# A change to a kernel

A Trainium2 kernel in Tile. Each change is traced through the code before it is run; then its result is given, and at the end why.

## The inputs

From the reference program:

~~~python
D_MODEL = 1024
BATCH = 1
SEQ = 512
DEPTH = 1
HGRN_KDIM = 128
HGRN_VDIM = 128
HGRN_HEADS = D_MODEL // HGRN_KDIM
HGRN_WIDTH = HGRN_HEADS * HGRN_KDIM
GLA_CHUNK = 64
SG_CHUNK = 128
SG_GROUP_CH = 128
SG_GROUPS = D_MODEL // SG_GROUP_CH
SG_WIDTH = SG_GROUPS * SG_GROUP_CH
IN_SPLITS = (HGRN_WIDTH, HGRN_WIDTH, HGRN_WIDTH, HGRN_WIDTH, HGRN_WIDTH,
             SG_WIDTH, SG_WIDTH, SG_WIDTH, D_MODEL, D_MODEL)
IN_WIDTH = 5 * HGRN_WIDTH + 3 * SG_WIDTH + 2 * D_MODEL
RMS_EPS = 1e-6
LN_EPS = 1e-5
LB_FLOOR = 1e-20
DEPTH_2 = 2
GRID_W = 64
CTX_LEN = 256
N_MIXERS = 2
BLK = 128
WINDOW = 128
ROPE_BASE = 10000.0
EPS = 1e-6
NEG_INF = -1e30
A_HEADS = 16
A_KV_HEADS = 4
A_GROUP = A_HEADS // A_KV_HEADS
A_HEAD_DIM = 64
A_WIDTH = A_HEADS * A_HEAD_DIM
A_KV_WIDTH = A_KV_HEADS * A_HEAD_DIM
A_IN = A_WIDTH + 2 * A_KV_WIDTH + A_WIDTH
B_HEADS = 16
B_NOPE = 64
B_ROPE = 32
B_V = 64
B_Q_RANK = 256
B_KV_RANK = 128
B_WIDTH = B_HEADS * B_V
_drawn_inputs = setup_inputs
def setup_inputs(seed=0):
    out = dict(first_inputs(seed))
    for name, value in second_inputs(seed + 1).items():
        if name != "x":
            out[name + "_2"] = value
    return out
def setup_inputs(seed=0):
    import zlib
    import numpy as np
    out = dict(_drawn_inputs(seed))
    spreads = {}
    factors = {'gnorm_w': 3.68,
     'ln_w': 5.623,
     'ln_b': 8.0,
     'b_s': 3.073,
     'norm_g_0_2': 8.0,
     'ada_b_0_2': 3.962,
     'a_sinks_0_2': 8.0,
     'norm_g_1_2': 8.0,
     'ada_b_1_2': 5.299,
     'b_q_norm_1_2': 8.0,
     'b_kv_norm_1_2': 8.0}
    for name, (base, spread) in spreads.items():
        noise = np.random.default_rng([zlib.crc32(name.encode()), seed]).standard_normal(out[name].shape)
        drawn = base * np.exp(spread * noise) if base else spread * noise
        out[name] = __import__('jax').numpy.asarray(drawn.astype(out[name].dtype))
    for name, factor in factors.items():
        out[name] = (out[name] * factor).astype(out[name].dtype)
    return out
~~~

## The kernel

This version passes the check below. Parts that the changes do not touch are left out, as marked.

~~~python
from contextlib import ExitStack
from functools import partial
import numpy as np
import concourse.bacc as bacc
import concourse.bass as bass
import concourse.tile as tile
from concourse import mybir
from concourse.bass_utils import run_bass_kernel_spmd
F32 = mybir.dt.float32
F32R = mybir.dt.float32r
U8 = mybir.dt.uint8
AF = mybir.ActivationFunctionType
ALU = mybir.AluOpType
AX = mybir.AxisListType
PSUM = bass.MemoryType.PSUM
P = 128
D = 1024
T = 512
C = 256
KD = D // P
NPG = 24
GW = 256
EPS = 1e-6
POOL = 4
FA, FB, FC, FD, FE = 2.0, 2.0, 1.0, 3.0, 4.0
LOW = 400
def view(t, off, dims):
    return bass.AP(tensor=t.tensor, offset=t.offset + off, ap=[list(t.ap[0])] + [list(d) for d in dims])
def advance(gen, cost):
    while cost > 0:
        c = next(gen, None)
        if c is None:
            return
        cost -= c
def run(gen):
    for _ in gen:
        pass
def f32(ap):
    return ap.bitcast(F32)
class Feat:
    def __init__(self, k, n, w, dt=F32, name="f", page=None):
        self.per = 1024 // w
        self.w = w
        self.pages = [(page or k.page)([P, min(self.per, n - i), w], dt, name) for i in range(0, n, self.per)]
    def __getitem__(self, i):
        return self.pages[i // self.per][:, i % self.per, :]
class Split:
    def __init__(self, k, n, w, name, page=None):
        self.n = n
        ph, pl = page if isinstance(page, tuple) else (page, page)
        self.h = Feat(k, n, w, F32R, name + "h", ph)
        self.l = Feat(k, n, w, F32R, name + "l", pl)
    def cols(self, a, b):
        return [(self.h[i][:, a:b], self.l[i][:, a:b]) for i in range(self.n)]
    def all(self):
        return [(self.h[i], self.l[i]) for i in range(self.n)]
class Gran:
    def __init__(self, h, l):
        self.h, self.l = h, l
        self.n, self.w = h.shape[1], h.shape[-1]
    def cols(self, a, b):
        return [(self.h[:, i, a:b], self.l[:, i, a:b]) for i in range(self.n)]
    def all(self):
        return self.cols(0, self.w)
class K:
    def __init__(self, ctx, tc, A):
        self.tc, self.nc, self.A = tc, tc.nc, A
        e = ctx.enter_context
        self.uid = 0
        self.later, self.tick, self.fills = [], 0, None
        self.const = e(tc.tile_pool(name="const", bufs=1))
        self.wp = e(tc.tile_pool(name="wp", bufs=1))
        self.sm = e(tc.tile_pool(name="sm", bufs=4))
        self.page = self.pages(e(tc.tile_pool(name="pg", bufs=NPG)), "pg", NPG)
        self.dram = e(tc.tile_pool(name="dram", bufs=1, space=bass.MemoryType.DRAM))
        self.psg = e(tc.tile_pool(name="psg", bufs=2, space=PSUM))
        self.pst = e(tc.tile_pool(name="pst", bufs=2, space=PSUM))
        self.wide, self.turn = False, {"g": 0, "t": 0}
        self.ident = self.cload("ident", [P, P])
        self.identr = self.const.tile([P, P], F32R, name="identr")
        self.nc.vector.tensor_copy(self.identr, self.ident)
        self.nhalf = self.const.tile([P, 4], F32, name="nhalf")
        self.nc.gpsimd.memset(self.nhalf, -0.5)
    def unit(self, *fs):
        self.tick += 1
        due = [x for x in self.later if x[0] <= self.tick]
        self.later = [x for x in self.later if x[0] > self.tick]
        for _, f in due:
            f()
        self.later += [(self.tick + 1 + i, f) for i, f in enumerate(fs)]
        if self.fills and self.tick > self.wait:
            gen, left, units = self.fills
            due = left / max(units, 1)
            while due > 0 and self.fills:
                c = next(gen, None)
                if c is None:
                    self.fills = None
                else:
                    due, left = due - c, left - c
                    self.fills = (gen, max(left, 0.0), units - 1)
    def flush(self):
        while self.later:
            self.unit()
    def filling(self, gen, cost, units, wait=0):
        self.filled()
        self.wait = self.tick + wait
        self.fills = (gen, cost, units)
    def filled(self):
        if self.fills:
            run(self.fills[0])
        self.fills = None
    def n(self, s):
        self.uid += 1
        return f"{s}_{self.uid}"
    def cload(self, name, shape, dt=F32):
        t = self.const.tile(shape, dt, name="c_" + name)
        self.nc.sync.dma_start(t, self.A[name])
        return t
    def scratch(self, n, w, name, dt=F32):
        return self.dram.tile([n, P, w], dt, name=name)
    def load(self, src, nt, name="x"):
        out = []
        for t in range(nt):
            x = self.page([P, D], F32, name)
            self.nc.sync.dma_start(x, src[t])
            out.append(x)
        return out
    def pages(self, pool, tag, bufs):
        return lambda shape, dt=F32, name="pg": pool.tile(shape, dt, tag=tag, name=self.n(name), bufs=bufs)
    def small(self, n, name):
        return self.sm.tile([P, n], F32, tag=f"{name}{n}", name=self.n(name))
    def bload(self, src, n, name):
        t = self.page([P, n], F32, name)
        self.nc.sync.dma_start(t, src.partition_broadcast(P))
        return t
    def bank(self, pool, tag):
        self.turn[tag] += 1
        if self.wide and self.turn[tag] % 2:
            return self.psa.tile([P, 1024], F32, tag="sc", name=self.n("px"))[:, 0:512]
        return pool.tile([P, 512], F32, tag=tag, name=self.n("ps" + tag))
    def ps(self):
        return self.bank(self.psg, "g")
    def pt(self):
        return self.bank(self.pst, "t")
    def raw(self, src):
        t = self.wp.tile(list(src.shape), F32, tag="raw", name=self.n("raw"), bufs=3)
        self.nc.sync.dma_start(t, src)
        return t
    def granule(self, src):
        nc = self.nc
        shape = list(src.shape)
        h = self.wp.tile(shape, F32R, tag="wh", name=self.n("wh"), bufs=2)
        l = self.wp.tile(shape, F32R, tag="wl", name=self.n("wl"), bufs=2)
        step = max(1024 // shape[2], 1) if len(shape) == 3 else shape[1]
        for a in range(0, shape[1], step):
            b = min(a + step, shape[1])
            m = b - (b - a) * POOL // 8
            raw = self.raw(src[:, a:b])
            nc.scalar.copy(h[:, a:b], raw)
            if m < b:
                nc.gpsimd.tensor_tensor(l[:, m:b], raw[:, m - a:], f32(h[:, m:b]), op=ALU.subtract)
            nc.vector.tensor_tensor(l[:, a:m], raw[:, :m - a], f32(h[:, a:m]), op=ALU.subtract)
        return Gran(h, l)
    def split(self, h, l, x):
        self.nc.scalar.copy(h, x)
        self.nc.vector.tensor_tensor(l, x, f32(h), op=ALU.subtract)
    def evac_split(self, h, l, ps, scale=None):
        nc = self.nc
        if scale is None:
            nc.scalar.copy(h, ps)
            nc.vector.tensor_tensor(l, ps, f32(h), op=ALU.subtract)
        else:
            nc.scalar.activation(h, ps, AF.Copy, scale=scale)
            nc.vector.scalar_tensor_tensor(l, ps, scale, f32(h), op0=ALU.mult, op1=ALU.subtract)
    def mm3(self, ps, lhs, rhs):
        run(self.mm3y(ps, lhs, rhs))
    def mm3y(self, ps, lhs, rhs):
        n = len(lhs)
        w = ps.free_size() / 2400
        for i in range(n):
            (a, b), (c, d) = lhs[i], rhs[i]
            for j, (x, y) in enumerate(((a, c), (a, d), (b, c))):
                self.nc.tensor.matmul(ps, x, y, start=i == 0 and j == 0, stop=i == n - 1 and j == 2)
            if i < n - 1:
                yield 3 * w
    def tm_halves(self, act, w, nt, fn):
        for h in range(2):
            gs = [self.granule(w[2 * h + i]) for i in range(2)]
            for t in range(nt):
                for i in range(2):
                    ps = self.ps()[:, 0:GW]
                    self.mm3(ps, act.cols(t * P, (t + 1) * P), gs[i].all())
                    fn(t, slice((2 * h + i) * GW, (2 * h + i + 1) * GW), ps)
    def rsqrt(self, ss, n, scale, eps):
        nc = self.nc
        m = self.small(n, "rs")
        nc.vector.tensor_scalar(m, ss, scale, eps, op0=ALU.mult, op1=ALU.add)
        r = self.small(n, "rr")
        nc.gpsimd.tensor_tensor(r, m, self.nhalf[:, 0:n], op=ALU.pow)
        return r
    def rms(self, x, page):
        n = x.shape[1]
        ss = self.small(1, "ss")
        junk = page([P, n], F32, "junk")
        self.nc.scalar.activation(junk, x, AF.Square, accum_out=ss)
        return self.rsqrt(ss, 1, 1.0 / n, EPS)
    def transpose_split(self, y, name, scale=None, page=None):
        nt = len(y)
        o = Split(self, KD, nt * P, name, page)
        for kd in range(KD):
            ps = self.pt()
            for t in range(nt):
                self.nc.tensor.transpose(ps[:, t * P:(t + 1) * P], y[t][:, kd * P:(kd + 1) * P], self.ident)
            self.evac_split(o.h[kd], o.l[kd], ps[:, 0:nt * P], scale and scale(kd))
        return o
    def normed(self, xn, junk):
        for x in xn:
            r = self.rms(x, junk)
            self.nc.vector.tensor_scalar(x, x, r, None, op0=ALU.mult)
    def modulate(self, xn, g1, sh, name, junk, tmps):
        self.normed(xn, junk)
        o = Split(self, KD, len(xn) * P, name)
        run(self.turned(o, xn, g1, sh, tmps))
        return o
    def turned(self, o, xn, g1, sh, tmps):
        nc = self.nc
        nt = len(xn)
        w = nt * P
        for kd in range(KD):
            ps = self.pt()
            for t in range(nt):
                nc.tensor.transpose(ps[:, t * P:(t + 1) * P], xn[t][:, kd * P:(kd + 1) * P], self.ident)
            a, b = g1[:, kd:kd + 1], sh[:, kd:kd + 1]
            nc.scalar.activation(o.h[kd], ps[:, 0:w], AF.Identity, bias=b, scale=a)
            tmp = tmps([P, w], F32, "mtmp")
            nc.vector.scalar_tensor_tensor(tmp, ps[:, 0:w], a, f32(o.h[kd]), op0=ALU.mult, op1=ALU.subtract)
            nc.vector.tensor_scalar(o.l[kd], tmp, b, None, op0=ALU.add)
            yield 0.11 * nt
def first_block(k, top, ctx):
    tc, nc, A = k.tc, k.nc, k.A
    c = k.const
    normw = k.cload("norm_w", [P, KD])
    xt = k.load(A["x"], 4)
    for x in xt:
        r = k.rms(x, k.page)
        nc.vector.tensor_scalar(x, x, r, None, op0=ALU.mult)
    hT = k.transpose_split(xt, "hT", lambda kd: normw[:, kd:kd + 1])
    lbr = k.cload("lower_bounds", [P, 16])
    oml = c.tile([P, 16], F32, name="oml")
    lbm = c.tile([P, 16], F32, name="lbm")
    lb, mx, rc, p0 = (k.small(16, "lb" + s) for s in "abcd")
    nc.vector.tensor_tensor(mx, lbr, lbr, op=ALU.max)
    nc.vector.tensor_tensor(lb, lbr, mx, op=ALU.subtract)
    nc.scalar.activation(lb, lb, AF.Exp)
    nc.vector.reciprocal(rc, lb)
    nc.vector.tensor_tensor(p0, lb, rc, op=ALU.mult)
    nc.vector.tensor_tensor(p0, p0, p0, op=ALU.subtract)
    nc.vector.tensor_scalar(oml, p0, -1.0, 1.0, op0=ALU.mult, op1=ALU.add)
    nc.vector.tensor_scalar(lbm, p0, 1e-20, None, op0=ALU.max)
    mf = k.page([P, 7, P], F32, "mf")
    nc.sync.dma_start(mf, A["lvl_masks"])
    gnw = k.cload("gnorm_w", [P, 1])
    bs = k.cload("b_s", [P, 8])
    W = A["w_in"]
    def tm_group(off, fn):
        for t2 in range(4):
            g = k.granule(W[off + t2])
            for t in range(4):
                ps = k.ps()[:, 0:GW]
                k.mm3(ps, hT.cols(t * P, (t + 1) * P), g.all())
                fn(t, slice(t2 * GW, (t2 + 1) * GW), ps)
    def fm(g, j):
        ps = k.ps()
        k.mm3(ps, g.cols(j * P, (j + 1) * P), hT.all())
        return ps
    ya = [k.page([P, D], F32, "ya") for _ in range(4)]
    def ga_evac(t, cs, ps):
        sg = k.sm.tile([P, GW], F32, tag="sg", name=k.n("sg"), bufs=2)
        nc.scalar.activation(sg, ps, AF.Sigmoid)
        nc.vector.tensor_tensor(ya[t][:, cs], ps, sg, op=ALU.mult)
    tm_group(16, ga_evac)
    with tc.tile_pool(name="gl", bufs=1) as glp, tc.tile_pool(name="psl", bufs=3, space=PSUM) as psl, tc.tile_pool(name="psad", bufs=1, space=PSUM) as k.psad:
        masks = glp.tile([P, 7, P], U8, name="masks")
        nc.vector.tensor_copy(masks, mf)
        glpage, glp2 = k.pages(glp, "gl", 6), k.pages(glp, "gl2", 6)
        for pr in range(4):
# ... lines 287 to 310 left out
            V = glp2([P, 4, GW], F32, "V")
# ... lines 312 to 317 left out
    k.psa = top.enter_context(tc.tile_pool(name="psa", bufs=2, space=PSUM))
# ... lines 319 to 322 left out
    ugb = [k.page([P, D], F32, "ugb") for _ in range(4)]
    tm_group(20, lambda t, cs, ps: nc.scalar.activation(ugb[t][:, cs], ps, AF.Gelu_apprx_tanh))
    v = [k.page([P, D], F32, "v") for _ in range(4)]
    tm_group(24, lambda t, cs, ps: nc.scalar.activation(v[t][:, cs], ps, AF.Gelu_apprx_tanh))
    sgp = ctx.enter_context(tc.tile_pool(name="sgp", bufs=1, reuse_waits="tile"))
    page = k.pages(sgp, "sg", 12)
# ... lines 329 to 337 left out
    for t in range(4):
# ... lines 339 to 343 left out
        r = k.rsqrt(mv[:, 1:2], 1, 1.0, 1e-5)
        nc.vector.tensor_scalar(v[t], v[t], mv[:, 0:1], r, op0=ALU.subtract, op1=ALU.mult)
        nc.vector.tensor_tensor(v[t], v[t], lnw, op=ALU.mult)
        nc.vector.tensor_tensor(v[t], v[t], lnb, op=ALU.add)
        for i in range(4):
            k.split(vh[i][:, t, :], vl[i][:, t, :], v[t][:, i * GW:(i + 1) * GW])
    def gb_evac(t, cs, ps):
        sg = k.sm.tile([P, GW], F32, tag="sg", name=k.n("sg"), bufs=2)
        u = ugb[t][:, cs]
        nc.scalar.activation(sg, ps, AF.Sigmoid)
        nc.vector.tensor_tensor(u, ps, u, op=ALU.mult)
        nc.vector.tensor_tensor(u, u, sg, op=ALU.mult)
    def gate(s, off):
        for t2 in range(4):
            g = k.granule(W[off + t2])
            for j in range(2):
                nc.scalar.activation(s[2 * t2 + j], fm(g, j), AF.Sigmoid)
    def proj(s, w, yT):
        for t2 in range(4):
            g = k.granule(A[w][t2])
            for j in range(2):
                ps = k.ps()
                k.mm3(ps, g.cols(j * P, (j + 1) * P), yT.all())
                m = s[2 * t2 + j]
                nc.vector.tensor_tensor(m, ps, m, op=ALU.mult)
    k.wide = True
    tm_group(28, gb_evac)
    sma = Feat(k, KD, T, F32, "sma")
    gate(sma, 32)
    proj(sma, "w_proj_a", yaT)
    for g in range(8):
        cs = slice(g * P, (g + 1) * P)
        ps = k.pt()
        half = slice(g % 2 * P, (g % 2 + 1) * P)
        k.mm3(ps.rearrange("p (n c) -> p n c", n=4), [(wsh[:, g, :], wsl[:, g, :])], [(vh[g // 2][:, :, half], vl[g // 2][:, :, half])])
        for n in range(4):
            nc.vector.scalar_tensor_tensor(ugb[n][:, cs], ps[:, n * P:(n + 1) * P], bs[:, g:g + 1], ugb[n][:, cs], op0=ALU.add, op1=ALU.mult)
    ybT = k.transpose_split(ugb, "ybT", None, (page, k.page))
    smb = Feat(k, KD, T, F32, "smb", page)
    gate(smb, 36)
    cx = k.load(A["ctx_2"], 2, "ctx")
    k.hcT = k.modulate(cx, *k.a0["c"], "hcT", page, page)
    proj(smb, "w_proj_b", ybT)
    mT = Split(k, KD, T, "mT")
    for kd in range(KD):
        nc.vector.tensor_tensor(sma[kd], sma[kd], smb[kd], op=ALU.add)
        k.split(mT.h[kd], mT.l[kd], sma[kd])
    x2 = k.load(A["x"], 4, "x2")
    fnw = k.bload(A["final_norm_w"], D, "fnw")
    def evac(t, cs, ps):
        xx = x2[t][:, cs]
        nc.vector.tensor_tensor(xx, ps, xx, op=ALU.add)
    k.tm_halves(mT, A["w_out"], 4, evac)
# ... lines 397 to 402 left out
def gla_head(k, psl, page, hd, j, F, Kp, QK, V, masks, ya):
    nc = k.nc
    Qr, KDg = QK[:, 0, :], QK[:, 1, :]
    Q = page([P, 2, T], F32, "Q")
    MKp = page([P, 2, T], F32, "MK")
    Ff = F.rearrange("p a t -> p (a t)")
    Ts, off = [view(QK, 0, [(256, 2), (1, 256)])], 0
    for lv in range(1, 7):
        nt = T >> (lv + 1)
        if lv == 6:
            off = 1024 - 2 * nt
        Ts.append(view(Ff, off, [(nt, 2), (1, nt)]))
        off += 2 * nt
    A_sb = KDg.rearrange("p (c t) -> p c t", c=4)
    S = MKp.rearrange("p a t -> p (a t)")[:, 0:768].rearrange("p (d c v) -> p d c v", d=2, c=3)
    KTs = [Ff[:, 384 * d:384 * d + 384].rearrange("p (c t) -> p c t", c=3) for d in range(2)]
    nc.vector.tensor_tensor(KDg, Kp[:, 0, :], Kp[:, 1, :], op=ALU.add)
    nc.vector.tensor_tensor(Q, F, view(Qr, 0, [(0, 2), (1, T)]), op=ALU.mult)
    def level(lhs, rhs):
        ps = psl.tile([P, 512], F32, tag="lv", name=k.n("lv"))
        for c in range(4):
            nc.tensor.matmul(ps[:, c * P:(c + 1) * P], lhs[:, c * P:(c + 1) * P], rhs(c), start=True, stop=True)
        return ps.rearrange("p (c t) -> p c t", c=4)
    nc.scalar.copy(A_sb, level(KDg, lambda c: Qr[:, c * P:(c + 1) * P]))
    Tp, nT = F, T
    for lv in range(7):
        B = 1 << lv
        n = T // (2 * B)
        MK = MKp[:, lv % 2, :]
        nc.gpsimd.tensor_copy(view(MK, 0, [(2 * B, n), (B, 2), (1, B)]), view(Kp, 0, [(2 * B, n), (B + T, 2), (1, B)]))
        ps = level(MK, lambda c: view(Q, T + c * P, [(2 * B, 64 // B), (B - T, 2), (1, B)]))
        nc.vector.copy_predicated(A_sb, view(masks, lv * P, [(0, 4), (1, P)]), ps)
        kr = view(Kp, 0, [(T + B, 2), (2 * B, n), (1, B)])
        nc.vector.tensor_tensor(kr, kr, view(Tp, 1, [(nT - 1, 2), (2, n), (0, B)]), op=ALU.mult)
        qr = view(Q, B, [(T - B, 2), (2 * B, n), (1, B)])
        nc.vector.tensor_tensor(qr, qr, view(Tp, 0, [(nT + 1, 2), (2, n), (0, B)]), op=ALU.mult)
        nc.vector.tensor_tensor(Ts[lv], view(Tp, 0, [(nT, 2), (2, n)]), view(Tp, 1, [(nT, 2), (2, n)]), op=ALU.mult)
        Tp, nT = Ts[lv], n
    for d in range(2):
        order = [0, 1, 2] if d == 0 else [3, 2, 1]
        ps = k.pt()
        for i, c in enumerate(order):
# ... lines 445 to 447 left out
        for i, c in enumerate(order):
            nc.tensor.matmul(ps[:, i * P:(i + 1) * P], KTs[d][:, i, :], V[:, c, j * P:(j + 1) * P], start=True, stop=True)
        nc.scalar.copy(S[:, d, 0, :], ps[:, 0:P])
        for i in (1, 2):
# ... lines 452 to 468 left out
class Ada:
    def __init__(self, k):
        self.k, nc = k, k.nc
        cin = k.cload("c_pair", [P, KD, 2])
        self.cs = k.const.tile([P, KD, 32], F32, name="cs")
        nc.gpsimd.memset(self.cs, 0.0)
        th = k.small(16, "th")
        nc.scalar.activation(th, cin.rearrange("p a b -> p (a b)"), AF.Tanh, scale=0.5)
        nc.vector.tensor_scalar(th, th, 0.5, 0.5, op0=ALU.mult, op1=ALU.add)
        nc.vector.tensor_tensor(self.cs[:, :, 0:2], th.rearrange("p (a b) -> p a b", b=2), cin, op=ALU.mult)
        self.at = 0
        self.rows = [k.const.tile([P, 3, GW], F32, name=f"arow{i}") for i in range(2)]
    def step(self, n):
        k, nc = self.k, self.k.nc
        for _ in range(n):
# ... lines 484 to 486 left out
            if kg == 0:
                self.acc = k.psad.tile([P, GW], F32, tag="ad", name=k.n("ad"))
            for i in range(2):
                raw = k.raw(k.A[f"ada_w_{li}_2"][b, kg][:, i, :])
                for j in range(4):
                    nc.tensor.matmul(self.acc[32 * j:32 * j + 32, :], self.cs[:, 2 * kg + i, :], raw[:, j * GW:(j + 1) * GW], start=kg == 0 and i == 0, stop=kg == 3 and i == 1)
            if kg == 3:
                nc.scalar.copy(self.rows[li][:, b, :], self.acc)
    def finish(self, li):
# ... lines 496 to 509 left out
        for i, nm in enumerate(("x", "c")):
            sh = k.const.tile([P, KD], F32, name=f"sh{li}{nm}")
            nc.vector.tensor_tensor(two(sh), view(ps, i, [(32, 4), (P, 2)]), two(bias[:, 0:KD]), op=ALU.add)
            sc = k.const.tile([P, KD], F32, name=f"sc{li}{nm}")
            nc.vector.tensor_tensor(two(sc), view(ps, 2 * P + i, [(32, 4), (P, 2)]), two(bias[:, KD:2 * KD]), op=ALU.add)
            nc.vector.scalar_tensor_tensor(sc, sc, 1.0, gain, op0=ALU.add, op1=ALU.mult)
            out[nm] = (sc, sh)
        return out
def gate_row(k, a, which):
    g = k.page([P, 4, GW], F32, "gate")
    d = a["gate"]
    k.nc.sync.dma_start(g, bass.AP(tensor=d.tensor, offset=d.offset + which * GW, ap=[[0, P], [32 * GW, 4], [1, GW]]))
    return g.rearrange("p a b -> p (a b)")
def silu_gate(k, out, ps):
    w = out.shape[1]
    th = k.th([P, w], F32, "th")
    k.nc.scalar.activation(th, ps, AF.Tanh, scale=0.5)
    k.nc.vector.scalar_tensor_tensor(out, th, 1.0, ps, op0=ALU.add, op1=ALU.mult)
def out_proj(k, og, wname, gate, src, nt, dst):
    nc = k.nc
    k.flush()
    xs = k.load(src, nt, "xr")
    o = Split(k, KD, nt * P, "og")
    for kd in range(KD):
        k.split(o.h[kd], o.l[kd], og[kd])
    def evac(t, cs, ps):
        tmp = k.sm.tile([P, GW], F32, tag="sg", name=k.n("sg"), bufs=2)
        nc.vector.tensor_tensor(tmp, ps, gate[:, cs], op=ALU.mult)
        nc.vector.tensor_tensor(xs[t][:, cs], xs[t][:, cs], tmp, op=ALU.add)
    k.tm_halves(o, k.A[wname], nt, evac)
    if dst is not None:
        for t in range(nt):
            nc.sync.dma_start(dst[t], xs[t])
    return xs
def part(gen, cost):
    while cost > 0:
        c = next(gen, None)
        if c is None:
            return
        cost -= c
        yield c
def out_part(k, og, a, b, wname, gate, xs, nt):
# ... lines 552 to 554 left out
    for kd in range(a, b):
        nc.scalar.copy(o.h[kd - a], og[kd])
        nc.gpsimd.tensor_tensor(o.l[kd - a], og[kd], f32(o.h[kd - a]), op=ALU.subtract)
    yield 1.0
    for h in range(4):
        g = k.granule(k.A[wname][h][:, a:b])
        cs = slice(h * GW, (h + 1) * GW)
        for t in range(nt):
            ps = k.ps()[:, 0:GW]
            yield from k.mm3y(ps, o.cols(t * P, (t + 1) * P), g.all())
            tmp = k.sm.tile([P, GW], F32, tag="sg", name=k.n("sg"), bufs=2)
            if far:
                xx = k.bt([P, GW], "cq")
                nc.sync.dma_start(xx, xs[0][t][:, cs])
            else:
                xx = xs[t][:, cs]
            nc.vector.tensor_tensor(tmp, ps, gate[:, cs], op=ALU.mult)
            nc.gpsimd.tensor_tensor(xx, xx, tmp, op=ALU.add)
            if far:
                nc.sync.dma_start(xs[1][t][:, cs], xx)
            yield 0.3
class Struct:
    pass
class CtxKV:
    def __init__(self, k):
        vc = k.page([P, 2, 2, P], F32, "vc")
        self.v = [vc[:, 0], vc[:, 1]]
        self.k = [k.page([P, 2, 2, C], F32R, "kcT") for _ in range(2)]
        self.og = [k.page([P, 4, C], F32, "ogc") for _ in range(2)]
def rope(k, out, ps, cos, sin, n, reps):
    nc = k.nc
    w = reps * n
    q = 16 if n == 128 else 8
    t2 = k.rt([P, w], F32, "rt")
    nc.vector.tensor_tensor(out, ps, view(cos, 0, [(0, reps), (1, n)]), op=ALU.mult)
    for h in range(2):
        d = [(n, reps), (2 * q, n // (2 * q)), (1, q)]
        nc.vector.tensor_tensor(view(t2, h * q, d), view(ps, (1 - h) * q, d), view(sin, h * q, [(0, reps)] + d[1:]), op=ALU.mult)
    nc.vector.tensor_tensor(out, out, t2, op=ALU.add)
def a_keys(k, kp, ks):
    nc = k.nc
    src = view(kp, 0, [(64, 2), (0, 2), (1, 64)])
    hh = ks[:, 0, :].rearrange("p (v d e) -> p v d e", v=2, d=2)
    ll = ks[:, 1, :].rearrange("p (v d e) -> p v d e", v=2, d=2)
    nc.scalar.copy(hh, src)
    nc.vector.tensor_tensor(ll, src, f32(hh), op=ALU.subtract)
def a_queries(k, q):
    nc = k.nc
    qs = k.t4([P, 8, P], F32R, "qs")
    src = q.rearrange("p (h e) -> p h e", e=64)
    nc.scalar.activation(qs[:, :, 0:64], src, AF.Copy, scale=0.125)
    nc.vector.scalar_tensor_tensor(qs[:, :, 64:128], src, 0.125, f32(qs[:, :, 0:64]), op0=ALU.mult, op1=ALU.subtract)
    qT = k.page([P, 8, P], F32R, "qT")
    for h4 in range(2):
# ... lines 609 to 613 left out
def ctx_gates(k, hT, kv):
    nc, A = k.nc, k.A
    kv.g = k.scratch(2, 1024, "gcd")
    W = A["a_w_in_0_2"]
    for p in range(2):
        og = kv.og[p]
        for t2 in range(2):
# ... lines 621 to 626 left out
def mixer_a_ctx(k, hT, kv):
    nc, A = k.nc, k.A
    kv.q = k.scratch(4, 1024, "qcd")
    W = A["a_w_in_0_2"]
# ... lines 631 to 650 left out
def mixer_a_ctx2(k, kv, p, page):
    og = page([P, 4, C], F32, "ogc")
    k.nc.sync.dma_start(og.rearrange("p h t -> p (h t)"), kv.g[p])
    for t in range(2):
        q = k.page([P, 8, P], F32R, "qcT")
        k.nc.sync.dma_start(f32(q).rearrange("p h t -> p (h t)"), kv.q[2 * p + t])
        a_attend(k, p, t, q, None, None, kv, og)
    return [og[:, i, :] for i in range(4)]
def a_attend(k, p, t, qT, kT, v, kv, og):
    nc = k.nc
    b0, b1 = (max(t - 1, 0), min(t + 2, 4)) if kT else (0, 0)
    nb = b1 - b0
    lo = 512 - nb * P
    n = C + nb * P
    if nb:
        side = [b for b in (t - 1, t + 1) if b0 <= b < b1]
        w0 = 0 if side[0] < t else 1
        wn = k.win[:, w0:w0 + len(side), :]
        outer = lambda sc: view(sc, lo + (side[0] - b0) * P, [(2 * P, len(side)), (1, P)])
    for h2 in range(2):
        pTs = []
        for j in range(2):
            h0 = (2 * p + j) * 4 + 2 * h2
            hs = slice(h0, h0 + 2)
            nm, sums = k.small(2, "nm"), k.small(2, "sums")
            prs = []
            for g in range(2):
                sc = k.psa.tile([P, 1024], F32, tag="sc", name=k.n("sc"))
                q = qT[:, 4 * j + 2 * h2 + g, :]
                for i in range(2):
                    nc.tensor.matmul(sc[:, 512:768], q, kv.k[p][:, j, i, :], start=i == 0, stop=i == 1)
                if nb:
                    for i in range(2):
                        nc.tensor.matmul(sc[:, lo:512], q, kT[j][:, i, b0 * P:b1 * P], start=i == 0, stop=i == 1)
                        if i == 0:
                            nc.tensor.matmul(outer(sc), k.identr, wn, start=False, stop=False)
                s = sc[:, lo:768]
                ng = nm[:, g:g + 1]
                nc.vector.tensor_reduce(ng, s, axis=AX.X, op=ALU.max, negate=True)
                pr = k.atp.tile([P, n], F32, tag="p", name=k.n("p"), bufs=4)
                nc.scalar.activation(pr, s, AF.Exp, bias=ng, accum_out=sums[:, g:g + 1])
                prs.append(pr)
            fs = [partial(a_weights, k, hs, n, nb, nm, sums, prs, pTs)]
            if j == 1:
                fs.append(partial(a_values, k, p, t, h2, pTs, b0, nb, v, kv, og))
            k.unit(*fs)
def a_weights(k, hs, n, nb, nm, sums, prs, pTs):
    nc = k.nc
    low, ab, r = k.small(2, "low"), k.small(4, "ab"), k.small(2, "rcp")
    nc.vector.tensor_tensor(low, nm, k.nsink[:, hs], op=ALU.min)
    nc.vector.tensor_tensor(ab[:, 0:2], low, nm, op=ALU.subtract)
    nc.vector.tensor_tensor(ab[:, 2:4], low, k.nsink[:, hs], op=ALU.subtract)
    nc.scalar.activation(ab, ab, AF.Exp)
    nc.vector.tensor_tensor(r, sums, ab[:, 0:2], op=ALU.mult)
# ... lines 705 to 708 left out
    pT = k.atp.tile([P, nb + 2, 256], F32, tag="pT", name=k.n("pT"), bufs=3)
    for b in range(0, nb + 2, 2):
        m = min(2, nb + 2 - b)
        ps = k.pt()
        for i in range(m):
# ... lines 714 to 717 left out
def a_values(k, p, t, h2, pTs, b0, nb, v, kv, og):
    nc = k.nc
    po = k.pt()
    for b in range(nb + 2):
        for j in range(2):
            vv = v[:, b0 + b, :] if b < nb else kv.v[p][:, b - nb, :]
            nc.tensor.matmul(po[64 * j:64 * j + 64, 0:256], vv[:, 64 * j:64 * j + 64], pTs[j][:, b, :], start=b == 0, stop=b == nb + 1)
    o = og.pages[2 * p + h2] if v is not None else og[:, 2 * h2:2 * h2 + 2, :]
    o = o[:, :, t * P:(t + 1) * P]
    nc.vector.tensor_tensor(o, po[:, 0:256].rearrange("p (g t) -> p g t", t=P), o, op=ALU.mult)
def mixer_a(k, ax, hT, xd, kv, dst, cdst):
    nc, A = k.nc, k.A
    W = A["a_w_in_0_2"]
# ... lines 731 to 733 left out
    def kv_proj(p):
        kT = kTs[p] = [k.page([P, 2, T], F32R, "kT") for _ in range(2)]
        g = k.granule(W[4 + p])
        for t in range(4):
            ps = k.ps()[:, 0:GW]
            yield from k.mm3y(ps, hT.cols(t * P, (t + 1) * P), g.all())
            nc.scalar.activation(vall[:, p, t, :], ps[:, P:GW], AF.Copy, scale=0.5)
            kr = k.t2([P, P], F32, "kr")
            rope(k, kr, ps[:, 0:P], k.cosa[:, t, :], k.sina[:, t, :], P, 1)
            ks = k.t2([P, 2, 256], F32R, "ks")
            a_keys(k, kr, ks)
            yield 0.3
            pt = k.pt()
            for i in range(4):
                nc.tensor.transpose(pt[:, i * P:(i + 1) * P].bitcast(F32R), ks[:, i % 2, (i // 2) * P:(i // 2 + 1) * P], k.identr)
            for j in range(2):
                nc.scalar.copy(kT[j][:, :, t * P:(t + 1) * P], pt[:, 256 * j:256 * j + 256].rearrange("p (i t) -> p i t", i=2))
            yield 0.5
    def q_proj(p):
        gq = [k.granule(W[2 * p]), k.granule(W[2 * p + 1])]
        qTs[p] = []
        for t in range(4):
            ps = k.ps()
            for i in range(2):
                yield from k.mm3y(ps[:, i * GW:(i + 1) * GW], hT.cols(t * P, (t + 1) * P), gq[i].all())
            qr = k.t2([P, T], F32, "qr")
            rope(k, qr, ps, k.cosa[:, t, :], k.sina[:, t, :], P, 4)
            yield 0.3
            qTs[p].append(a_queries(k, qr))
            yield 1.0
    def g_proj(p):
        for t2 in range(2):
            g = k.granule(W[6 + 2 * p + t2])
            for j in range(2):
                ps = k.ps()
                yield from k.mm3y(ps, g.cols(j * P, (j + 1) * P), hT.all())
                silu_gate(k, og[4 * p + 2 * t2 + j], ps)
                yield 0.6
    def chain(*gs):
        for g in gs:
            yield from g
    def attend(p, ts):
        for t in ts:
            a_attend(k, p, t, qTs[p][t], kTs[p], vall[:, p], kv, og)
    for g in (kv_proj(0), q_proj(0), g_proj(0)):
        run(g)
    k.wide = False
    k.filling(chain(g_proj(1), kv_proj(1), q_proj(1)), 56.0, 23)
    attend(0, (0, 1))
    ogc = mixer_a_ctx2(k, kv, 0, k.cp)
    attend(0, (2, 3))
    k.filled()
    gx, gc = gate_row(k, ax, 0), gate_row(k, ax, 1)
    x = k.load(xd, 4, "xr")
    k.filling(out_part(k, og, 0, 4, "a_w_o_0_2", gx, x, 4), 22.0, 14, 2)
    attend(1, range(4))
    k.filling(out_part(k, og, 4, 8, "a_w_o_0_2", gx, x, 4), 22.0, 6, 2)
    ogc += mixer_a_ctx2(k, kv, 1, k.page)
    k.filled()
    if dst is not None:
        for t in range(4):
            nc.sync.dma_start(dst[t], x[t])
    k.wide = True
    c = out_proj(k, ogc, "a_w_o_0_2", gc, A["ctx_2"], 2, cdst)
    return x, c
def mixer_b(k, a1, x, cx, xd):
    nc, A = k.nc, k.A
    W = A["b_w_in_1_2"]
    with k.tc.high_priority(offset=LOW):
        hT = k.modulate(x, *a1["x"], "h1T", k.page, k.t2)
    qg = k.cload("b_q_norm_1_2", [P, 2])
    kg = k.cload("b_kv_norm_1_2", [P, 1])
    cqT = Split(k, 2, T, "cqT")
    ckT = Split(k, 1, 768, "ckT")
    krT = k.page([P, 768], F32R, "krT")
    def queries(ps):
        ss = k.small(1, "ss")
        cq = k.bt([P, GW], "cq")
        nc.scalar.activation(cq, ps, AF.Square, accum_out=ss)
        r = k.rsqrt(ss, 1, 96.0 / GW, 96.0 * EPS)
        nc.vector.tensor_scalar(cq, ps, r, None, op0=ALU.mult)
        return cq
    def turn_queries(cq, t):
        pt = k.pt()
        ts = slice(t * P, (t + 1) * P)
        for kd in range(2):
            nc.tensor.transpose(pt[:, kd * P:(kd + 1) * P], cq[:, kd * P:(kd + 1) * P], k.ident)
        for kd in range(2):
            k.evac_split(cqT.h[kd][:, ts], cqT.l[kd][:, ts], pt[:, kd * P:(kd + 1) * P], qg[:, kd:kd + 1])
    def keys(ps, t):
# ... lines 824 to 829 left out
        if t < 2:
            nc.vector.tensor_copy(kr, ps[:, 128:160])
        else:
            rope(k, kr, ps[:, 128:160], k.cosb[:, t - 2, :], k.sinb[:, t - 2, :], 32, 1)
        ks = k.bt([P, 64], "krs", F32R)
        nc.scalar.copy(ks[:, 0:32], kr)
        nc.vector.tensor_tensor(ks[:, 32:64], kr, f32(ks[:, 0:32]), op=ALU.subtract)
        return ck, ks
    def turn_keys(ck, ks, t):
        ts = slice(t * P, (t + 1) * P)
        pt = k.pt()
        nc.tensor.transpose(pt[:, 0:P], ck[:, 0:P], k.ident)
        nc.tensor.transpose(pt[0:64, P:2 * P].bitcast(F32R), ks, k.identr)
        k.evac_split(ckT.h[0][:, ts], ckT.l[0][:, ts], pt[:, 0:P], kg[:, 0:1])
        nc.scalar.copy(krT[0:64, ts], pt[0:64, P:2 * P])
    og = Feat(k, KD, T, F32, "og")
    def gates():
        for t2 in range(4):
            g = k.granule(W[t2])
            for j in range(2):
                ps = k.ps()
                yield from k.mm3y(ps, g.cols(j * P, (j + 1) * P), hT.all())
                silu_gate(k, og[2 * t2 + j], ps)
                yield 0.6
# ... lines 854 to 870 left out
    def rotary(i):
        gr = k.granule(A["b_w_uqr"][i])
        st.qrs = []
        for t in range(4):
# ... lines 875 to 878 left out
            if t % 2 == 0:
                qpg = k.page([P, 2, 8, 64], F32R, "qrs")
            qs = qpg[:, t % 2]
            src = qr.rearrange("p (h e) -> p h e", e=32)
            nc.scalar.copy(qs[:, :, 0:32], src)
            nc.vector.tensor_tensor(qs[:, :, 32:64], src, f32(qs[:, :, 0:32]), op=ALU.subtract)
            st.qrs.append(qs.rearrange("p h e -> p (h e)"))
            yield 0.3
    for c in rotary(0):
        advance(fill, FC * c)
    hcT = Split(k, KD, C, "hc1T")
    for c in k.turned(hcT, cx, *a1["c"], k.t2):
        advance(fill, FD * c)
    gk = k.granule(A["b_w_k"])
    new = []
    for t in range(2):
        ps = k.ps()[:, 0:160]
        k.mm3(ps, hcT.cols(t * P, (t + 1) * P), gk.all())
        new.append(keys(ps, t))
        advance(fill, FE)
    for t in range(2):
        turn_keys(*new[t], t)
    run(fill)
    kp = [[k.atp.tile([P, 768], F32R, tag=f"kh{j}{i}", name=f"kh{j}{i}") for i in range(2)] for j in range(2)]
    k.kh = [kp, [[k.page([P, 768], F32R, "kh") for i in range(2)] for j in range(2)]]
    k.qb = [k.page([P, 2, T], F32R, "qb") for _ in range(2)]
    for x in k.kh[0][1] + k.kh[1][1] + [q.rearrange("p a t -> p (a t)") for q in k.qb]:
        nc.gpsimd.memset(f32(x[32:64, :]), 0.0)
    for kh in k.kh:
        for i in range(2):
            for j, r in ((0, slice(64, 96)), (1, slice(0, 32))):
                nc.vector.tensor_copy(kh[j][i][r, :], krT[32 * i:32 * i + 32, :])
    def prepare_pair(pair):
        if pair == 4:
            yield from rotary(1)
        if pair % 2 == 0:
            gm = k.granule(A["b_w_m"][pair // 2])
            cut = lambda a, b, n: Gran(*(x[:, a:b].rearrange("p (n w) -> p n w", n=n) for x in (gm.h, gm.l)))
            st.gn, st.gkn, gv = cut(0, 512, 2), cut(512, 768, 1), cut(768, 1024, 1)
            st.vs = Feat(k, 6, GW, F32, "vb")
            for s in range(0, 6, 2):
                ps = k.ps()
                for i in range(2):
                    yield from k.mm3y(ps[:, i * GW:(i + 1) * GW], ckT.cols((s + i) * P, (s + i + 1) * P), gv.all())
                    yield 0.3
                nc.scalar.activation(st.vs.pages[s // 4][:, s % 4:s % 4 + 2, :], ps.rearrange("p (i w) -> p i w", i=2), AF.Copy, scale=0.5)
        q, kh = k.page([P, 2, T], F32R, "qa"), k.kh[pair % 2]
        st.cur = (q, k.qb[pair % 2]), kh, pair % 2, st.vs, og[pair]
        yield from b_pair(k, pair, st.cur[0], kh, st.gn, st.gkn, cqT, ckT, st.qrs)
    run(prepare_pair(0))
    k.wide = False
    xs = [xd[t] for t in range(4)]
    xm = k.scratch(4, D, "x4d")
    out0 = None
    for pair in range(8):
        cur = st.cur
        if pair == 4:
            gate = gate_row(k, a1, 0)
            out0 = out_part(k, og, 0, 4, "b_w_o_1_2", gate, (xs, [xm[t] for t in range(4)]), 4)
        for t2 in range(2):
            if t2 == 0 and pair < 7:
                k.filling(prepare_pair(pair + 1), 2.6 + 2.0 * (pair % 2) + 3.6 * (pair == 3), 4)
            elif out0:
                k.filling(part(out0, 5.2), 5.2, 4)
            b_attend(k, t2, *cur)
        k.filled()
    k.flush()
    k.wide = True
    x = k.load(xm, 4, "xr")
    run(out_part(k, og, 4, 8, "b_w_o_1_2", gate, x, 4))
    return x
def b_pair(k, pair, q, kh, gn, gkn, cqT, ckT, qrs):
    nc = k.nc
    ws = pair % 2 * P
    nope = (slice(0, 64), slice(64, 128))
    ps = k.ps()
    yield from k.mm3y(ps, gn.cols(ws, ws + P), cqT.all())
    for j in range(2):
        r = nope[j]
        nc.scalar.copy(q[j][r, 0, :], ps[r, :])
        nc.vector.tensor_tensor(q[j][r, 1, :], ps[r, :], f32(q[j][r, 0, :]), op=ALU.subtract)
    pt = k.pt()
    cs = slice(pair % 4 * P, (pair % 4 + 1) * P)
    for t in range(4):
        nc.tensor.transpose(pt[:, t * P:(t + 1) * P].bitcast(F32R), qrs[t][:, cs], k.identr)
    yield 0.7
    for i in range(2):
        nc.scalar.copy(q[0][64:96, i, :], pt[32 * i:32 * i + 32, :])
        nc.vector.tensor_copy(q[1][0:32, i, :], pt[64 + 32 * i:96 + 32 * i, :])
    for a, b in ((0, 512), (512, 768)):
        ps = k.ps()[:, 0:b - a]
        yield from k.mm3y(ps, gkn.cols(ws, ws + P), ckT.cols(a, b))
        for j in range(2):
            r = nope[j]
            k.evac_split(kh[j][0][r, a:b], kh[j][1][r, a:b], ps[r, :])
        yield 0.5
def b_attend(k, t2, q, kh, hp, vs, o):
# ... lines 976 to 978 left out
    for j in range(2):
        r = rows[j]
        kh_, kl_ = (x[r, :] for x in kh[j])
        pT = k.atp.tile([P, 6, 256], F32, tag="pT", name=k.n("pT"), bufs=3)
        pTs.append(pT)
        for ti in range(2):
            ts = slice((2 * t2 + ti) * P, (2 * t2 + ti + 1) * P)
            qh, ql = q[j][r, 0, ts], q[j][r, 1, ts]
            sc = k.psa.tile([P, 1024], F32, tag="sc", name=k.n("sc"))
            for a, b in ((0, 512), (512, 768)):
                nc.tensor.matmul(sc[:, a:b], qh, kh_[:, a:b], start=True, stop=False)
                nc.tensor.matmul(sc[:, a:b], qh, kl_[:, a:b], start=False, stop=False)
                nc.tensor.matmul(sc[:, a:b], ql, kh_[:, a:b], start=False, stop=True)
            nm, sm = k.small(1, "nm"), k.small(1, "sums")
            nc.vector.tensor_reduce(nm, sc[:, 0:768], axis=AX.X, op=ALU.max, negate=True)
            pr = k.atp.tile([P, 768], F32, tag="p", name=k.n("p"), bufs=3)
            nc.scalar.activation(pr, sc[:, 0:768], AF.Exp, bias=nm, accum_out=sm)
# ... lines 996 to 999 left out
def b_weights(k, sm, pr, pT):
    nc = k.nc
    r = k.small(1, "rcp")
    nc.vector.reciprocal(r, sm)
    nc.vector.tensor_scalar(pr, pr, r, None, op0=ALU.mult)
    for b3 in range(2):
        pt = k.pt()[:, 0:384]
        for i in range(3):
            b = 3 * b3 + i
            nc.tensor.transpose(pt[:, i * P:(i + 1) * P], pr[:, b * P:(b + 1) * P], k.ident)
        nc.scalar.copy(pT[:, 3 * b3:3 * b3 + 3, :], pt.rearrange("p (b t) -> p b t", b=3))
def b_values(k, hl0, t2, pTs, vs, o):
    nc = k.nc
    po = k.pt()[:, 0:256]
    for b in range(6):
        for j in range(2):
            nc.tensor.matmul(po[64 * j:64 * j + 64, :], vs[b][:, (hl0 + j) * 64:(hl0 + j) * 64 + 64], pTs[j][:, b, :], start=b == 0, stop=b == 5)
    oo = o[:, t2 * 256:(t2 + 1) * 256]
    nc.vector.tensor_tensor(oo, po, oo, op=ALU.mult)
def program(tc, A, out):
    with ExitStack() as ctx:
        k = K(ctx, tc, A)
        nc = k.nc
        k.ada = Ada(k)
        with ExitStack() as c1:
            x, xd = first_block(k, ctx, c1)
        k.sink = k.const.tile([P, 16], F32, name="sink")
        nc.sync.dma_start(k.sink, A["a_sinks_0_2"].partition_broadcast(P))
        k.nsink = k.const.tile([P, 16], F32, name="nsink")
        nc.vector.tensor_scalar(k.nsink, k.sink, -1.0, None, op0=ALU.mult)
        a0, a1 = k.a0, k.a1
        x3d, c3d = k.scratch(4, D, "x3d"), k.scratch(2, D, "c3d")
        with tc.tile_pool(name="atp", bufs=1, reuse_waits="tile") as k.atp:
            k.t4, k.t2 = k.pages(k.atp, "t4", 2), k.pages(k.atp, "t2", 3)
            k.th, k.rt, k.cp = k.pages(k.atp, "th", 1), k.t2, k.pages(k.atp, "cp", 1)
            ca = lambda n, shape: k.atp.tile(shape, F32, tag=n, name=n)
            k.cosa, k.sina, winf = ca("cos_a", [P, 4, P]), ca("sin_a", [P, 4, P]), k.t2([P, 384], F32, "winf")
            for d, n in ((k.cosa, "cos_a"), (k.sina, "sin_a"), (winf, "window")):
                nc.sync.dma_start(d, A[n])
            k.win = k.atp.tile([P, 2, P], F32R, tag="win", name="win")
            nc.vector.tensor_copy(k.win, view(winf, 0, [(2 * P, 2), (1, P)]))
            kv = CtxKV(k)
            ctx_gates(k, k.hcT, kv)
            with tc.high_priority(offset=LOW):
                hT = k.modulate(x, *a0["x"], "h0T", k.t4, k.t2)
            mixer_a_ctx(k, k.hcT, kv)
            x, cx = mixer_a(k, a0, hT, xd, kv, x3d, c3d)
        for n, d in (("dbg_x2", xd), ("dbg_x3", x3d), ("dbg_c3", c3d)):
            if n in A:
                nc.sync.dma_start(A[n], d)
        with tc.tile_pool(name="btp", bufs=1, reuse_waits="tile") as k.atp:
            k.t4, k.t2 = k.page, k.pages(k.atp, "t2", 2)
            k.th, k.rt = k.t2, k.pages(k.atp, "rt", 2)
            k.bt = lambda shape, tag, dt=F32: k.atp.tile(shape, dt, tag=tag, name=k.n(tag), bufs=2)
            k.cosb, k.sinb = k.cload("cos_b", [P, 4, 32]), k.cload("sin_b", [P, 4, 32])
            x = mixer_b(k, a1, x, cx, x3d)
            fg = k.bload(A["final_g_2"], D, "fg")
            for t in range(4):
                r = k.rms(x[t], k.page)
                nc.vector.scalar_tensor_tensor(x[t], x[t], r, fg, op0=ALU.mult, op1=ALU.mult)
                nc.sync.dma_start(out[t * P:(t + 1) * P, :], x[t])
def rope_tables(dim, reps):
    rows, cols = np.divmod(np.arange(T), 64)
    nf = dim // 4
    inv = (np.float32(10000.0) ** (-np.arange(nf, dtype=np.float32) / np.float32(nf))).astype(np.float32)
    ar, ac = rows.astype(np.float32)[:, None] * inv, cols.astype(np.float32)[:, None] * inv
    ang = np.concatenate([ar, ar, ac, ac], -1)
    sign = np.repeat(np.array([-1, 1, -1, 1], np.float32), nf)
    lay = lambda a: np.ascontiguousarray(np.tile(a, (1, reps)).reshape(4, P, dim * reps).transpose(1, 0, 2)).astype(np.float32)
    return lay(np.cos(ang)), lay(np.sin(ang) * sign)
def prepare(inputs):
    f = {n: np.asarray(a) for n, a in inputs.items()}
    def gran(w, g=GW):
        kk, n = w.shape
        return np.ascontiguousarray(w.reshape(kk // P, P, n // g, g).transpose(2, 1, 0, 3))
    def col(v):
        return np.ascontiguousarray(v.reshape(-1, P).T)
    A = {}
# ... lines 1078 to 1089 left out
        A[n] = gran(f[n][0])
# ... lines 1091 to 1110 left out
    A["a_w_o_0_2"] = gran(f["a_w_o_0_2"][perm])
    A["cos_a"], A["sin_a"] = rope_tables(64, 2)
    A["cos_b"], A["sin_b"] = rope_tables(32, 1)
    t, s = np.arange(P)[:, None], np.arange(3 * P)[None] - P
# ... lines 1115 to 1130 left out
def kernel(**inputs):
    arrays = prepare(inputs)
    nc = bacc.Bacc("TRN2", target_bir_lowering=False, num_devices=1)
    A = {n: nc.dram_tensor(n, a.shape, mybir.dt.from_np(a.dtype), kind="ExternalInput").ap() for n, a in arrays.items()}
    out = nc.dram_tensor("out", (T, D), F32, kind="ExternalOutput").ap()
    with tile.TileContext(nc, schedule_with_timeline_sim=True) as tc:
        program(tc, A, out)
    r = run_bass_kernel_spmd(nc, [arrays], core_ids=[0])
    return r.results[0]["out"].reshape(1, T, D)
~~~

## The check

Each version is built for the chip and then run in the instruction-level simulator with its race detector on. The run must end, and the outputs must be finite and agree with the reference within bounds. A version can fail by a data race, a semaphore race, a deadlock, NaN or inf, wrong values, a read of memory that it has not written, or a refusal by the build. The simulator fills memory that was never written with NaN and refuses most reads of bytes that still belong to an earlier tile. Tile gives a tile its slot at its first write; tiles of one tag take their slots in the order in which the code first writes them, while other ready work may be reordered; a deadlock over slots is found when the kernel is built. The race detector takes semaphore waits and drains, with what follows from them, as order. Queue order serves between TensorE's matmuls and transposes, except in the row-tile case below; on another engine it does not order a compute instruction's write after an earlier compute instruction's read, whatever the distance. It also counts as data races, when nothing orders them, two engines on one PSUM bank and 32-partition quadrant, reads included; two matmuls from different row tiles of one tiling mode into one bank and quadrant; and two Pool instructions in which different Q7 cores both read or both write the same 16 partitions, the cores being counted from each operand's start partition. A wait on an engine's compute instruction covers its earlier compute instructions. Most reads of SBUF or PSUM bytes last written under another tensor's name are refused, padding included.

## Change 1, to the kernel above

~~~diff
--- before.py
+++ after.py
@@ -18,10 +18,11 @@
 T = 512
 C = 256
 KD = D // P
-NPG = 24
+NPG = 22
 GW = 256
 EPS = 1e-6
 POOL = 4
+SA, SB = 4, 8
 FA, FB, FC, FD, FE = 2.0, 2.0, 1.0, 3.0, 4.0
 LOW = 400
 def view(t, off, dims):
@@ -75,6 +76,7 @@
         self.dram = e(tc.tile_pool(name="dram", bufs=1, space=bass.MemoryType.DRAM))
         self.psg = e(tc.tile_pool(name="psg", bufs=2, space=PSUM))
         self.pst = e(tc.tile_pool(name="pst", bufs=2, space=PSUM))
+        self.share = POOL
         self.wide, self.turn = False, {"g": 0, "t": 0}
         self.ident = self.cload("ident", [P, P])
         self.identr = self.const.tile([P, P], F32R, name="identr")
@@ -154,12 +156,13 @@
         step = max(1024 // shape[2], 1) if len(shape) == 3 else shape[1]
         for a in range(0, shape[1], step):
             b = min(a + step, shape[1])
-            m = b - (b - a) * POOL // 8
+            m = b - (b - a) * self.share // 8
             raw = self.raw(src[:, a:b])
             nc.scalar.copy(h[:, a:b], raw)
             if m < b:
                 nc.gpsimd.tensor_tensor(l[:, m:b], raw[:, m - a:], f32(h[:, m:b]), op=ALU.subtract)
-            nc.vector.tensor_tensor(l[:, a:m], raw[:, :m - a], f32(h[:, a:m]), op=ALU.subtract)
+            if a < m:
+                nc.vector.tensor_tensor(l[:, a:m], raw[:, :m - a], f32(h[:, a:m]), op=ALU.subtract)
         return Gran(h, l)
     def split(self, h, l, x):
         self.nc.scalar.copy(h, x)
@@ -777,7 +780,7 @@
             a_attend(k, p, t, qTs[p][t], kTs[p], vall[:, p], kv, og)
     for g in (kv_proj(0), q_proj(0), g_proj(0)):
         run(g)
-    k.wide = False
+    k.wide, k.share = False, SA
     k.filling(chain(g_proj(1), kv_proj(1), q_proj(1)), 56.0, 23)
     attend(0, (0, 1))
     ogc = mixer_a_ctx2(k, kv, 0, k.cp)
@@ -793,7 +796,7 @@
     if dst is not None:
         for t in range(4):
             nc.sync.dma_start(dst[t], x[t])
-    k.wide = True
+    k.wide, k.share = True, POOL
     c = out_proj(k, ogc, "a_w_o_0_2", gc, A["ctx_2"], 2, cdst)
     return x, c
 def mixer_b(k, a1, x, cx, xd):
@@ -902,8 +905,8 @@
     kp = [[k.atp.tile([P, 768], F32R, tag=f"kh{j}{i}", name=f"kh{j}{i}") for i in range(2)] for j in range(2)]
     k.kh = [kp, [[k.page([P, 768], F32R, "kh") for i in range(2)] for j in range(2)]]
     k.qb = [k.page([P, 2, T], F32R, "qb") for _ in range(2)]
-    for x in k.kh[0][1] + k.kh[1][1] + [q.rearrange("p a t -> p (a t)") for q in k.qb]:
-        nc.gpsimd.memset(f32(x[32:64, :]), 0.0)
+    for x in k.kh[0][1] + k.kh[1][1] + [q[:, i, :] for q in k.qb for i in range(2)]:
+        nc.vector.tensor_scalar(x[32:64, :], krT[0:32, 0:x.shape[1]] if x.shape[1] <= 768 else view(krT[0:32, :], 0, [(0, 2), (1, 512)]), 0.0, 0.0, op0=ALU.max, op1=ALU.min)
     for kh in k.kh:
         for i in range(2):
             for j, r in ((0, slice(64, 96)), (1, slice(0, 32))):
@@ -926,7 +929,7 @@
         st.cur = (q, k.qb[pair % 2]), kh, pair % 2, st.vs, og[pair]
         yield from b_pair(k, pair, st.cur[0], kh, st.gn, st.gkn, cqT, ckT, st.qrs)
     run(prepare_pair(0))
-    k.wide = False
+    k.wide, k.share = False, SB
     xs = [xd[t] for t in range(4)]
     xm = k.scratch(4, D, "x4d")
     out0 = None
@@ -1033,7 +1036,8 @@
             k.t4, k.t2 = k.pages(k.atp, "t4", 2), k.pages(k.atp, "t2", 3)
             k.th, k.rt, k.cp = k.pages(k.atp, "th", 1), k.t2, k.pages(k.atp, "cp", 1)
             ca = lambda n, shape: k.atp.tile(shape, F32, tag=n, name=n)
-            k.cosa, k.sina, winf = ca("cos_a", [P, 4, P]), ca("sin_a", [P, 4, P]), k.t2([P, 384], F32, "winf")
+            cs = k.page([P, 2, 4, P], F32, "cosa")
+            k.cosa, k.sina, winf = cs[:, 0], cs[:, 1], k.t2([P, 384], F32, "winf")
             for d, n in ((k.cosa, "cos_a"), (k.sina, "sin_a"), (winf, "window")):
                 nc.sync.dma_start(d, A[n])
             k.win = k.atp.tile([P, 2, P], F32R, tag="win", name="win")
~~~

### Trace

1. Hunks in order.
 - `NPG = 22`: tag "pg" loses two 4 KiB slots. `SA, SB = 4, 8` are new.
 - `self.share = POOL`, set in `K.__init__`.
 - `granule`: `m` uses `self.share`; the vector subtract gets a guard.
 - `mixer_a`: `share` becomes SA, then POOL.
 - `mixer_b`: the Pool memset of rows 32:64 of the six odd tiles becomes a VectorE `tensor_scalar` reading `krT`, with `qb` cut into halves; later `share` becomes SB.
 - `program`: cos and sin tables leave tags "cos_a" and "sin_a" of atp for one "pg" page `cs`.

2. `granule` with share 4: shape[1] = 8, shape[2] = 256 gives step 4. For a = 0, b = 4: m = 4 - 4*4//8 = 2. For a = 4: m = 6. This equals the former arithmetic, and SA = 4 alters nothing.

3. `granule` with share 8: a = 0, b = 4 gives m = 0. Pool gets `l[:, 0:4]`, `raw[:, 0:]`, `f32(h[:, 0:4])`, with equal shapes. For a = 4, b = 8: m = 4, and `raw[:, m - a:]` is again `raw[:, 0:]`. `if a < m` skips the empty vector slice. For n = 2 granules (the 1024-wide one has step 1) m = a as well. All operands are SBUF tiles, so Pool's lack of PSUM access is not touched. Every byte of `l` is written. Closed by `m < b`, which holds whenever `a < b`.

4. The zeroing. `x` runs over two `kh` tiles of 768 columns per set, and `q[:, i, :]` of 512 columns. `x.shape[1] <= 768` is always true, so the `view` arm never runs. The source is `krT[0:32, 0:768]` or `[0:32, 0:512]`, with matching shape. Who writes `krT`? `nc.scalar.copy(krT[0:64, ts], pt[0:64, P:2 * P])` in `turn_keys`, per t. Tokens 0 and 1 come from the printed loop `turn_keys(*new[t], t)`; the calls for 2 to 5 are among the lines left out. The passing code copies all 768 columns of rows 0:64 of `krT` into `kh` just below, so those bytes exist at this point.
 max(v, 0) then min(., 0) is 0 for any finite v. One SBUF input, starting in quadrant 0, output in quadrant 1: the two-input quadrant hazard of the Trainium skill (VectorE page) needs two SBUF tensor inputs, so it does not arise. The output is F32R, as with other VectorE writes here. The later writers, `tensor_copy(kh[j][i][r, :], ...)` with rows 0:32 of the odd tile, touch other rows, and Tile adds the waits. Closed with correct zeros.

5. The table page. `cs` is [P, 2, 4, P], 1024 floats, one page. `cs[:, 0]` and `cs[:, 1]` are [P, 4, P]; the DMAs of "cos_a" and "sin_a" fill both halves before `rope` reads `k.cosa[:, t, :]`. `view(cos, 0, ...)` keeps the slice's offset through `t.offset + off`. Values are right. The cost is one more "pg" slot, held until the last `rope` of `q_proj(1)`.

6. Question: do 22 slots suffice in `mixer_a` with that extra page? Slots go at first write, and release follows the last access. Pages live when the attention of p = 0 starts (lines 731-733 are left out, so `vall` is not counted):
 - `vc` 1 and `kcT` 2, read by `kv.k[p]`, `kv.v[p]` through the p = 1 attends (`kv.og` is not counted, since `mixer_a_ctx2` reloads from `kv.g`): 3
 - `cs`: 1
 - `hT`, Split of 8 features 512 wide, 2 per page, h and l: 8, read until `q_proj(1)`
 - `kT` of p = 0, each [P, 2, T]: 2
 - `qT` of p = 0, [P, 8, P]: 4
 - `og` pages 0 and 1, written by `g_proj(0)`: 2. `og.pages[2 * p + h2]` shows two pages per p.
 Sum 20. `og` has no printed constructor; `Feat` defaults to `k.page`, and the atp tags made with `k.pages` (t4 of 2, t2 of 3, th and cp of 1) could not hold four lasting pages. This assumption is kept in mind.

7. Run the fill: `k.filling(chain(g_proj(1), kv_proj(1), q_proj(1)), 56.0, 23)`, about 2.43 per unit. One attend is 4 units (h2 by j). `g_proj(1)`: each group costs 7 * 0.64 + 0.6 = 5.1, four of them 20.3. `og` page 2 appears near cost 4.5 (unit 2), page 3 near 14.6 (unit 6). At unit 2 the count is 21. After unit 4, `qT[0]` of t = 0 is done: 20. At unit 6: 21. After unit 8, `qT` of t = 1 is done: 20.

8. Units 9 to 12 are `mixer_a_ctx2(k, kv, 0, k.cp)` at t = 0: its `og` is on tag "cp", but `q = k.page(..., "qcT")` takes a page: 21. `kv_proj(1)` reaches its first `nc.scalar.copy(kT[j][:, :, t * P:...], ...)` at cost 20.3 + 2.24 + 0.3 = 22.9, in unit 10. Two new pages: j = 0 takes slot 22, j = 1 has none. Before the change the count here was 22 of 24 with the same omissions.

9. Can something release a slot? `qcT` of t = 0 is last read in unit 12. Suppose those reads do get through and `kT[1]` takes that slot. Then held: 3 + 1 + 8 + kT(0) 2 + qT 2 (t = 2, 3) + og 4 + kT(1) 2 = 22. Next in code order comes `qcT` of t = 1, which needs a 23rd.
 The next release would be `qT` of t = 2, by `attend(0, (2, 3))`. Its scores need `k.psa.tile(..., tag="sc")`, whose tiles are first written in code order; the "sc" tiles of context t = 1 precede and their matmuls read the missing `qcT`. `hT` is released only after `q_proj(1)`, whose `qT` pages follow in "pg" order. `cs` waits for the same `rope`. `kT(0)` waits for `attend(0, (2, 3))`. So every holder waits on the blocked page.

10. Does the assumed detail matter? If `vall` is a page too, the total is one worse, so the shortage comes earlier. If the fill lagged by a few units, the shortage would move: with `qcT` gone at unit 16, the base is 20 plus kT(1) 2, which is 22, and `qT` of p = 1 (four pages before its predecessors are all free) needs more. Only `og` living outside "pg" would relieve it, which its four lasting pages make unlikely. The old count reaches 24 in the same place if `vall` is a page (3 + 8 + 1 + 2 + 2 + 4 + 2 + 2 `qT` of p = 1 around unit 18), exactly the old NPG, which supports the inventory.

11. Earlier place, briefly: during `modulate(x, ..., "h0T")` the pages are x 4, hcT 4, cs 1, hT 8 and up to 5 of kv, at most 22. That fits; the failure stays in the attention of p = 0.

12. Weighing. The share split, the zeroing and the table views hold. The page budget does not: two fewer slots and one more lasting tenant leave "pg" about three short while `kv_proj(1)` and the context queries interleave, and the cycle runs through "pg" and "sc" order. Forecast: the build finds a deadlock over slots before any value is computed.

Verdict before the run: it deadlocks (chance of passing: 8 in 100).

### Result

The version deadlocked.

~~~text
DeadlockException: Deadlock detected!
Tile kT_1159_8900 (needed by I-8999, InstTensorCopy from kernel.py::753) is waiting for a slot of tag 'pg' of pool 'pg' (bufs=22); all of that tag's slots are held by cosa_813_6830, h0Th_868_7149, h0Th_869_7150, h0Th_870_7151, h0Th_871_7152, h0Tl_872_7153, h0Tl_873_7154, h0Tl_874_7155, h0Tl_875_7156, kT_1158_8899, kT_953_7711, kT_954_7712, kcT_816_6838, kcT_817_6839, og_948_7706, og_949_7707, og_950_7708, og_951_7709, qT_1005_8117, qT_1012_8188, v_952_7710, vc_815_6837.
Tile pst_1204_9102 (needed by I-9103, InstMatmult from kernel.py::727) is waiting for a slot of tag 't' of pool 'pst' (bufs=2); all of that tag's slots are held by pst_1180_8993, pst_1196_9068.
Tile wh_1452_10231 (needed by I-10235, InstTensorCopy from kernel.py::161) is waiting for a slot of tag 'wh' of pool 'wp' (bufs=2); all of that tag's slots are held by wh_1243_9272, wh_1247_9284.
Tile raw_1620_10984 (needed by I-10985, InstDMACopy from kernel.py::149) is waiting for a slot of tag 'raw' of pool 'wp' (bufs=3); all of that tag's slots are held by raw_1454_10233, raw_1504_10463, raw_1555_10693.
Tile rt_1264_9379 (needed by I-9381, InstTensorTensor from kernel.py::595) is waiting for a slot of tag 't2' of pool 'atp' (bufs=3); all of that tag's slots are held by ks_1212_9146, ks_1229_9223, qr_1263_9378.
Tile psg_1313_9604 (needed by I-9605, InstMatmult from kernel.py::186) is waiting for a slot of tag 'g' of pool 'psg' (bufs=2); all of that tag's slots are held by psg_1251_9296, psg_1281_9439.
If the tiles on a line above must be live at the same time, raise bufs= for their tag or give some of them another tag.
  line 1140, in kernel: with tile.TileContext(nc, schedule_with_timeline_sim=True) as tc:
~~~

## Trying a fix

Steps 5 to 9 found it: `kT_1159` is the 23rd page; the 22 holders include `cosa_813` and `v_952`. At `qT` of p = 1, t = 2, tables outside, 24 are live in the order written. Both page lines are at fault.

~~~diff
--- before.py
+++ after.py
@@ -19,5 +19,5 @@
 C = 256
 KD = D // P
-NPG = 22
+NPG = 24
 GW = 256
 EPS = 1e-6
@@ -1037,6 +1037,5 @@
             k.th, k.rt, k.cp = k.pages(k.atp, "th", 1), k.t2, k.pages(k.atp, "cp", 1)
             ca = lambda n, shape: k.atp.tile(shape, F32, tag=n, name=n)
-            cs = k.page([P, 2, 4, P], F32, "cosa")
-            k.cosa, k.sina, winf = cs[:, 0], cs[:, 1], k.t2([P, 384], F32, "winf")
+            k.cosa, k.sina, winf = ca("cos_a", [P, 4, P]), ca("sin_a", [P, 4, P]), k.t2([P, 384], F32, "winf")
             for d, n in ((k.cosa, "cos_a"), (k.sina, "sin_a"), (winf, "window")):
                 nc.sync.dma_start(d, A[n])
~~~

The page supply and the space total return to those of the passing kernel, and nothing kept adds a page or alters slot order. The share of 8 and the VectorE zeroing stay and now run. The zeroing has one SBUF input, and all 768 columns of `krT` are likely written by then. A fault in that part, hidden so far, is the remaining risk. Chance of passing: 91 in 100.

The patched version passed the check.

The pass confirms that the slots and space of the kernel before the change suffice, and that share 8 and the VectorE zeroing hold together in the simulator; nothing was run on a chip. The patch cures the shortage and adds no order. It gives up the smaller `NPG` and the table page. That 24 pages are live there with the tables outside is a count, not a run. No run shows that either page line alone would deadlock.

## Why change 1 failed

The deciding rule is the stated behaviour of Tile: a slot is taken at the first write, in code order within a tag, and freed only after the last use. Before the change, two more slots and tables on their own tags of `atp` protected these lines. The try restores both, and returns three slots' worth of room, which removes the shortage rather than hiding it.

On a chip. The build stops while the instructions are being ordered, so no program exists and nothing reaches a chip.

The trace in hindsight. The forecast was right. Steps 6 to 8 decided it, and step 8's "j = 0 takes slot 22, j = 1 has none" is what the message shows. Its make-up differs: `qcT` is not among the holders, and v_952 takes that place. Steps 6 and 10 left that page open because its lines are not printed; the message shows it on "pg", and shows four og pages there, settling that guess. The sums 20, 21 and 22 recount correctly. Step 9's supposition that both kT pages get slots did not occur: with v_952 its 22 becomes 23. The "sc" order in steps 9 and 12 has no line in the message, which names "t" of `pst` instead. "About three short" in step 12 is unproven; one was short where the build stopped, and the patched version shows only that three slots' worth suffices. One detail of step 3 is false: the 1024-wide granule, `b_w_m`, is 2-D, as `x[:, a:b].rearrange("p (n w) -> p n w", n=n)` in `cut` shows, so its step is `shape[1]`, 1024, and not 1; `m = a` still holds there, and the deadlock does not depend on it.

To carry over. When a change lowers the slot count of a tag, or adds a long-lived tile to it, list every page alive at the tightest interleaving and check that at least one holder can be released without the page that waits, including through PSUM tags held by the blocked copy.
